# Moving the expert-output combine from the start of the next layer to the end of the same layer, with its semaphores and resets

A Trainium2 kernel in raw Bass, reviewed for correctness before it was run.

## The reference

~~~python
import math
import jax, jax.numpy as jnp
from jax import lax
import numpy as np
D_MODEL = 1024
BATCH = 1
SEQ = 512
DEPTH = 2
D_MIX = D_MODEL
SSD_HEADS = 8
SSD_HEAD_DIM = 64
SSD_WIDTH = SSD_HEADS * SSD_HEAD_DIM
SSD_GROUPS = 2
SSD_STATE = 128
SSD_CONV = 4
SSD_CHUNK = 128
SSD_CONV_DIM = SSD_WIDTH + 2 * SSD_GROUPS * SSD_STATE
MLA_HEADS = 4
MLA_Q_LORA = 256
MLA_KV_LORA = 128
MLA_NOPE = 64
MLA_ROPE = 32
MLA_V = 64
MLA_QK = MLA_NOPE + MLA_ROPE
MLA_WIDTH = MLA_HEADS * MLA_V
ROPE_BASE = 10000.0
MOBA_HEADS = 4
MOBA_HEAD_DIM = 64
MOBA_WIDTH = MOBA_HEADS * MOBA_HEAD_DIM
MOBA_BLOCK = 256
MOBA_TOPK = 3
Q_BLOCK = 128
REL_BUCKETS = 32
REL_MAX_DIST = 128
N_EXPERTS = 16
N_EXPERT_GROUPS = 4
EXPERTS_PER_GROUP = N_EXPERTS // N_EXPERT_GROUPS
TOPK_GROUPS = 1
TOPK_EXPERTS = 2
D_EXPERT = 512
EPS = 1e-6
IN_SIZES = (SSD_WIDTH, SSD_CONV_DIM, SSD_HEADS, MLA_Q_LORA, MLA_KV_LORA, MLA_ROPE, MOBA_WIDTH, MOBA_WIDTH, MOBA_WIDTH)
N_IN = sum(IN_SIZES)
kernel_name = "hybrid_ssd_mla_moba_moe_block"
def _rms(x):
    xf = x.astype(jnp.float32)
    return (xf * lax.rsqrt(jnp.mean(xf * xf, axis=-1, keepdims=True) + EPS)).astype(x.dtype)
def rms_norm(x, g):
    return _rms(x) * g
def rope(x):
    s, d = x.shape[1], x.shape[-1]
    half = d // 2
    inv = ROPE_BASE ** (-2.0 * jnp.arange(half, dtype=jnp.float32) / d)
    ang = jnp.arange(s, dtype=jnp.float32)[:, None] * inv[None, :]
    cos = jnp.cos(ang)[None, :, None, :]
    sin = jnp.sin(ang)[None, :, None, :]
    x1, x2 = x[..., :half], x[..., half:]
    return jnp.concatenate([x1 * cos - x2 * sin, x1 * sin + x2 * cos], axis=-1).astype(x.dtype)
def rel_bucket(n):
    max_exact = REL_BUCKETS // 2
    nf = jnp.maximum(n, max_exact).astype(jnp.float32)
    large = max_exact + (jnp.log(nf / max_exact) / math.log(REL_MAX_DIST / max_exact)
                         * (REL_BUCKETS - max_exact)).astype(jnp.int32)
    large = jnp.minimum(large, REL_BUCKETS - 1)
    return jnp.where(n < max_exact, n, large)
def causal_depthwise_conv(x, w, b):
    k, ch = w.shape
    y = lax.conv_general_dilated(x, w[:, None, :], window_strides=(1,), padding=[(k - 1, 0)],
                                 dimension_numbers=("NWC", "WIO", "NWC"), feature_group_count=ch)
    return y + b
def ssd_mixer(z, xbc, dt_raw, conv_w, conv_b, dt_bias, a_log, d_skip, norm_g):
    bsz, s, _ = z.shape
    g, r, p, n, L = SSD_GROUPS, SSD_HEADS // SSD_GROUPS, SSD_HEAD_DIM, SSD_STATE, SSD_CHUNK
    nc = s // L
    xbc = jax.nn.silu(causal_depthwise_conv(xbc, conv_w, conv_b))
    xs = xbc[..., :SSD_WIDTH].reshape(bsz, nc, L, g, r, p)
    bm = xbc[..., SSD_WIDTH:SSD_WIDTH + g * n].reshape(bsz, nc, L, g, n)
    cm = xbc[..., SSD_WIDTH + g * n:].reshape(bsz, nc, L, g, n)
    dt = jax.nn.softplus((dt_raw + dt_bias).astype(jnp.float32)).reshape(bsz, nc, L, g, r)
    a = -jnp.exp(a_log.astype(jnp.float32)).reshape(g, r)
    a_cum = jnp.cumsum(dt * a, axis=2)
    xdt = xs * dt[..., None]
    causal = jnp.tril(jnp.ones((L, L), dtype=bool))[None, None, :, :, None, None]
    seg = a_cum[:, :, :, None] - a_cum[:, :, None, :]
    decay = jnp.exp(jnp.where(causal, seg, -jnp.inf))
    cb = jnp.einsum("bclgn,bcsgn->bclsg", cm, bm)
    y_diag = jnp.einsum("bclsgr,bcsgrp->bclgrp", cb[..., None] * decay, xdt)
    to_end = jnp.exp(a_cum[:, :, -1:] - a_cum)
    states = jnp.einsum("bclgn,bclgrp->bcgrpn", bm, xdt * to_end[..., None])
    chunk_decay = jnp.exp(a_cum[:, :, -1])
    def step(h, inp):
        st, dc = inp
        return h * dc[..., None, None] + st, h
    h0 = jnp.zeros((bsz, g, r, p, n), states.dtype)
    _, h_prev = lax.scan(step, h0, (jnp.moveaxis(states, 1, 0), jnp.moveaxis(chunk_decay, 1, 0)))
    h_prev = jnp.moveaxis(h_prev, 0, 1)
    y_off = jnp.einsum("bclgn,bcgrpn->bclgrp", cm, h_prev) * jnp.exp(a_cum)[..., None]
    y = y_diag + y_off + xs * d_skip.reshape(g, r)[:, :, None]
    y = y.reshape(bsz, s, SSD_WIDTH).astype(z.dtype) * jax.nn.silu(z)
    y = _rms(y.reshape(bsz, s, g, SSD_WIDTH // g)).reshape(bsz, s, SSD_WIDTH)
    return y * norm_g
def dense_causal_attention(q, k, v, scale):
    bsz, s, h, dk = q.shape
    nq = s // Q_BLOCK
    qb = jnp.moveaxis(q.reshape(bsz, nq, Q_BLOCK, h, dk), 1, 0)
    kpos = jnp.arange(s)
    def one_block(args):
        qi, i = args
        logits = jnp.einsum("bqhd,bkhd->bhqk", qi, k).astype(jnp.float32) * scale
        qpos = i * Q_BLOCK + jnp.arange(Q_BLOCK)
        logits = jnp.where(kpos[None, :] <= qpos[:, None], logits, -jnp.inf)
        pr = jax.nn.softmax(logits, axis=-1).astype(v.dtype)
        return jnp.einsum("bhqk,bkhd->bqhd", pr, v)
    out = lax.map(one_block, (qb, jnp.arange(nq)))
    return jnp.moveaxis(out, 0, 1).reshape(bsz, s, h * v.shape[-1])
def mla_mixer(cq, ckv, krope, q_norm_g, w_uq, kv_norm_g, w_ukv, q_gain, k_gain):
    bsz, s, _ = cq.shape
    q = (rms_norm(cq, q_norm_g) @ w_uq).reshape(bsz, s, MLA_HEADS, MLA_QK)
    kv = (rms_norm(ckv, kv_norm_g) @ w_ukv).reshape(bsz, s, MLA_HEADS, MLA_NOPE + MLA_V)
    k_nope, v = kv[..., :MLA_NOPE], kv[..., MLA_NOPE:]
    q = jnp.concatenate([q[..., :MLA_NOPE], rope(q[..., MLA_NOPE:])], axis=-1)
    k_pe = jnp.broadcast_to(rope(krope[:, :, None, :]), (bsz, s, MLA_HEADS, MLA_ROPE))
    k = jnp.concatenate([k_nope, k_pe], axis=-1)
    q = rms_norm(q, q_gain)
    k = rms_norm(k, k_gain)
    return dense_causal_attention(q, k, v, MLA_QK ** -0.5)
def moba_mixer(q, k, v, q_gain, k_gain, rel_bias):
    bsz, s, _ = q.shape
    h, d, blk = MOBA_HEADS, MOBA_HEAD_DIM, MOBA_BLOCK
    q = rms_norm(q.reshape(bsz, s, h, d), q_gain)
    k = rms_norm(k.reshape(bsz, s, h, d), k_gain)
    v = v.reshape(bsz, s, h, d)
    nb = -(-s // blk)
    pad = nb * blk - s
    kblk = jnp.pad(k, ((0, 0), (0, pad), (0, 0), (0, 0))).reshape(bsz, nb, blk, h, d)
    vblk = jnp.pad(v, ((0, 0), (0, pad), (0, 0), (0, 0))).reshape(bsz, nb, blk, h, d)
    kmean = jnp.mean(kblk, axis=2)
    nq = s // Q_BLOCK
    qb = q.reshape(bsz, nq, Q_BLOCK, h, d)
    k_sel = min(MOBA_TOPK, nb)
    scale = d ** -0.5
    bias_t = rel_bias.T
    hidx3 = jnp.arange(h)[None, :, None]
    hidx4 = jnp.arange(h)[None, :, None, None]
    offs = jnp.arange(blk)
    def per_batch(args):
        qb_b, kblk_b, vblk_b, kmean_b = args
        k_by_head = jnp.moveaxis(kblk_b, 2, 0)
        v_by_head = jnp.moveaxis(vblk_b, 2, 0)
        def per_chunk(args2):
            qi, ci = args2
            qpos = ci * Q_BLOCK + jnp.arange(Q_BLOCK)
            own = (ci * Q_BLOCK) // blk
            gate = jnp.einsum("qhd,nhd->qhn", qi, kmean_b).astype(jnp.float32)
            gate = jnp.where((jnp.arange(nb) < own)[None, None, :], gate, -jnp.inf)
            top_val, top_idx = lax.top_k(gate, k_sel)
            valid = jnp.isfinite(top_val)
            gk = k_by_head[hidx3, top_idx]
            gv = v_by_head[hidx3, top_idx]
            sel = jnp.einsum("qhd,qhksd->qhks", qi, gk).astype(jnp.float32) * scale
            sel_dist = jnp.maximum(qpos[:, None, None, None] - (top_idx[..., None] * blk + offs), 0)
            sel = sel + bias_t[hidx4, rel_bucket(sel_dist)]
            sel = jnp.where(valid[..., None], sel, -jnp.inf)
            own_k = lax.dynamic_index_in_dim(kblk_b, own, axis=0, keepdims=False)
            own_v = lax.dynamic_index_in_dim(vblk_b, own, axis=0, keepdims=False)
            own_l = jnp.einsum("qhd,shd->qhs", qi, own_k).astype(jnp.float32) * scale
            dist = qpos[:, None] - (own * blk + offs)[None, :]
            own_l = own_l + jnp.moveaxis(bias_t[:, rel_bucket(jnp.maximum(dist, 0))], 0, 1)
            own_l = jnp.where((dist >= 0)[:, None, :], own_l, -jnp.inf)
            logits = jnp.concatenate([sel.reshape(Q_BLOCK, h, k_sel * blk), own_l], axis=-1)
            pr = jax.nn.softmax(logits, axis=-1).astype(v.dtype)
            p_sel = pr[..., :k_sel * blk].reshape(Q_BLOCK, h, k_sel, blk)
            p_own = pr[..., k_sel * blk:]
            return jnp.einsum("qhks,qhksd->qhd", p_sel, gv) + jnp.einsum("qhs,shd->qhd", p_own, own_v)
        return lax.map(per_chunk, (qb_b, jnp.arange(nq)))
    out = lax.map(per_batch, (qb, kblk, vblk, kmean))
    return out.reshape(bsz, s, h * d)
def moe_ffn(x, router_w, router_bias, w_gate, w_up, w_down):
    bsz, s, dm = x.shape
    t = x.reshape(-1, dm)
    scores = jax.nn.sigmoid((t @ router_w).astype(jnp.float32))
    biased = scores + router_bias.astype(jnp.float32)
    grp = biased.reshape(-1, N_EXPERT_GROUPS, EXPERTS_PER_GROUP)
    group_score = jnp.sum(lax.top_k(grp, 2)[0], axis=-1)
    _, gidx = lax.top_k(group_score, TOPK_GROUPS)
    gmask = jnp.sum(jax.nn.one_hot(gidx, N_EXPERT_GROUPS, dtype=jnp.float32), axis=-2) > 0
    emask = jnp.repeat(gmask, EXPERTS_PER_GROUP, axis=-1)
    _, eidx = lax.top_k(jnp.where(emask, biased, -jnp.inf), TOPK_EXPERTS)
    w = jnp.take_along_axis(scores, eidx, axis=-1)
    w = w / jnp.sum(w, axis=-1, keepdims=True)
    gates = jnp.sum(jax.nn.one_hot(eidx, N_EXPERTS, dtype=jnp.float32) * w[..., None], axis=-2).astype(t.dtype)
    out = jnp.zeros_like(t)
    for e in range(N_EXPERTS):
        hid = jax.nn.silu(t @ w_gate[e]) * (t @ w_up[e])
        out = out + gates[:, e:e + 1] * (hid @ w_down[e])
    return out.reshape(bsz, s, dm)
def setup_inputs(seed: int = 0) -> dict:
    key = jax.random.key(seed)
    ks = jax.random.split(key, 32)
    f32 = jnp.float32
    def nrm(k, shape, scale):
        return jax.random.normal(k, shape, f32) * scale
    def gain(k, shape):
        return 1.0 + 0.1 * jax.random.normal(k, shape, f32)
    dt = jnp.exp(jax.random.uniform(ks[9], (DEPTH, SSD_HEADS), f32, math.log(1e-3), math.log(1e-1)))
    return {
        "x": nrm(ks[0], (BATCH, SEQ, D_MODEL), 1.0),
        "c": nrm(ks[1], (BATCH, D_MODEL), 1.0),
        "ada_w": nrm(ks[2], (DEPTH, D_MODEL, 6 * D_MODEL), 0.5 * D_MODEL ** -0.5),
        "ada_b": nrm(ks[3], (DEPTH, 6 * D_MODEL), 0.02),
        "norm_mix_g": gain(ks[4], (DEPTH, D_MODEL)),
        "norm_ffn_g": gain(ks[5], (DEPTH, D_MODEL)),
        "w_in": nrm(ks[6], (DEPTH, D_MODEL, N_IN), D_MODEL ** -0.5),
        "ssd_conv_w": nrm(ks[7], (DEPTH, SSD_CONV, SSD_CONV_DIM), SSD_CONV ** -0.5),
        "ssd_conv_b": nrm(ks[8], (DEPTH, SSD_CONV_DIM), 0.02),
        "ssd_dt_bias": dt + jnp.log(-jnp.expm1(-dt)),
        "ssd_a_log": jnp.log(jax.random.uniform(ks[10], (DEPTH, SSD_HEADS), f32, 1.0, 16.0)),
        "ssd_d": gain(ks[11], (DEPTH, SSD_HEADS)),
        "ssd_norm_g": gain(ks[12], (DEPTH, SSD_WIDTH)),
        "mla_q_norm_g": gain(ks[13], (DEPTH, MLA_Q_LORA)),
        "mla_w_uq": nrm(ks[14], (DEPTH, MLA_Q_LORA, MLA_HEADS * MLA_QK), MLA_Q_LORA ** -0.5),
        "mla_kv_norm_g": gain(ks[15], (DEPTH, MLA_KV_LORA)),
        "mla_w_ukv": nrm(ks[16], (DEPTH, MLA_KV_LORA, MLA_HEADS * (MLA_NOPE + MLA_V)), MLA_KV_LORA ** -0.5),
        "mla_q_gain": gain(ks[17], (DEPTH, MLA_QK)),
        "mla_k_gain": gain(ks[18], (DEPTH, MLA_QK)),
        "mla_out_g": gain(ks[19], (DEPTH, MLA_WIDTH)),
        "moba_q_gain": gain(ks[20], (DEPTH, MOBA_HEAD_DIM)),
        "moba_k_gain": gain(ks[21], (DEPTH, MOBA_HEAD_DIM)),
        "moba_out_g": gain(ks[22], (DEPTH, MOBA_WIDTH)),
        "rel_bias": nrm(ks[23], (REL_BUCKETS, MOBA_HEADS), 0.5),
        "w_out": nrm(ks[24], (DEPTH, D_MIX, D_MODEL), D_MIX ** -0.5),
        "router_w": nrm(ks[25], (D_MODEL, N_EXPERTS), D_MODEL ** -0.5),
        "router_bias": nrm(ks[26], (N_EXPERTS,), 0.01),
        "moe_w_gate": nrm(ks[27], (DEPTH, N_EXPERTS, D_MODEL, D_EXPERT), D_MODEL ** -0.5),
        "moe_w_up": nrm(ks[28], (DEPTH, N_EXPERTS, D_MODEL, D_EXPERT), D_MODEL ** -0.5),
        "moe_w_down": nrm(ks[29], (DEPTH, N_EXPERTS, D_EXPERT, D_MODEL), D_EXPERT ** -0.5),
    }
def reference(x, c, ada_w, ada_b, norm_mix_g, norm_ffn_g, w_in, ssd_conv_w, ssd_conv_b, ssd_dt_bias,
              ssd_a_log, ssd_d, ssd_norm_g, mla_q_norm_g, mla_w_uq, mla_kv_norm_g, mla_w_ukv, mla_q_gain,
              mla_k_gain, mla_out_g, moba_q_gain, moba_k_gain, moba_out_g, rel_bias, w_out, router_w,
              router_bias, moe_w_gate, moe_w_up, moe_w_down):
    split_at = np.cumsum(IN_SIZES)[:-1].tolist()
    c_act = jax.nn.silu(c)
    for l in range(DEPTH):
        mod = (c_act @ ada_w[l] + ada_b[l])[:, None, :]
        sh_m, sc_m, g_m, sh_f, sc_f, g_f = jnp.split(mod, 6, axis=-1)
        hm = rms_norm(x, norm_mix_g[l]) * (1.0 + sc_m) + sh_m
        proj = hm @ w_in[l]
        z, xbc, dt_raw, cq, ckv, krope, mq, mk, mv = jnp.split(proj, split_at, axis=-1)
        y_ssd = ssd_mixer(z, xbc, dt_raw, ssd_conv_w[l], ssd_conv_b[l], ssd_dt_bias[l], ssd_a_log[l],
                          ssd_d[l], ssd_norm_g[l])
        y_mla = rms_norm(mla_mixer(cq, ckv, krope, mla_q_norm_g[l], mla_w_uq[l], mla_kv_norm_g[l],
                                   mla_w_ukv[l], mla_q_gain[l], mla_k_gain[l]), mla_out_g[l])
        y_moba = rms_norm(moba_mixer(mq, mk, mv, moba_q_gain[l], moba_k_gain[l], rel_bias), moba_out_g[l])
        y = jnp.concatenate([y_ssd, y_mla, y_moba], axis=-1) @ w_out[l]
        x = x + g_m * y
        hf = rms_norm(x, norm_ffn_g[l]) * (1.0 + sc_f) + sh_f
        x = x + g_f * moe_ffn(hf, router_w, router_bias, moe_w_gate[l], moe_w_up[l], moe_w_down[l])
    return x
_drawn_inputs = setup_inputs
def setup_inputs(seed=0):
    import zlib
    import numpy as np
    out = dict(_drawn_inputs(seed))
    spreads = {}
    factors = {'ssd_conv_b': 3.75, 'mla_q_gain': 2.685, 'mla_k_gain': 3.075, 'moba_q_gain': 3.334}
    for name, (base, spread) in spreads.items():
        noise = np.random.default_rng([zlib.crc32(name.encode()), seed]).standard_normal(out[name].shape)
        drawn = base * np.exp(spread * noise) if base else spread * noise
        out[name] = __import__('jax').numpy.asarray(drawn.astype(out[name].dtype))
    for name, factor in factors.items():
        out[name] = (out[name] * factor).astype(out[name].dtype)
    return out
~~~

## The kernel before

This version passed the check below.

Parts that the change does not touch are left out, as marked.

~~~python
from contextlib import ExitStack
import numpy as np
import concourse.bass as bass
from concourse import mybir
F32 = mybir.dt.float32
F32R = mybir.dt.float32r
I32 = mybir.dt.int32
ACT = mybir.ActivationFunctionType
ALU = mybir.AluOpType
AX = mybir.AxisListType
P = 128
S, D, DEPTH = 512, 1024, 2
T = S // P
KD = D // P
NH, HP, NST = 8, 64, 128
NIN = 2728
MH, DQ, DN, DR, DV = 4, 96, 64, 32, 64
NE, DE = 16, 512
NOV = 7
NTL = NE + 1
NT = 24
EPS = 1e-6
NEG = -1e30
MAXD = S - 1
Z0, DT0, CQ0, CKV0, KR0, MQ0, MK0, MV0, NPROJ = 0, 512, 520, 776, 904, 936, 1192, 1448, 1704
C_ID, C_TRI, C_NEG, C_STR, C_ONE, C_MASK = 0, 128, 256, 384, 512, 640
C_COS, C_SIN = 1152, 1216
C_EPS, C_REV4, C_REV16, C_IOTA16, C_IOTA7, C_UP = 1280, 1281, 1285, 1301, 1317, 1324
C_IOTA = C_UP + 33
C_TOK = C_IOTA + P
C_HALF = C_TOK + T * NT
C_FIRST = C_HALF + 1
C_N = C_FIRST + T
# ... lines 34 to 73 left out
class Counted:
    def __init__(self, eng, sem):
        self.eng, self.sem, self.n = eng, sem, 0
    def __call__(self, ins):
        ins.then_inc(self.sem, 1)
        self.n += 1
        self.eng.wait_ge(self.sem, self.n)
def trunk(nc, A, out, cpack, bucket_oh, relv, hf_rows, y_rows, mod_rows):
    ctx = ExitStack()
    address = {}
    def sb(name, shape, dt=F32):
        address[name] = -(-nc.sbuf_base // 32) * 32
        return ctx.enter_context(nc.sbuf_tensor(name, shape, dt))
    sems = []
    def sem(name):
        sems.append(ctx.enter_context(nc.semaphore(name)))
# ... lines 90 to 122 left out
    XB = 516
# ... lines 124 to 189 left out
    IN_ORDER = (3, 1, 2, 0, 4, 5)
# ... lines 191 to 236 left out
    ps = [ctx.enter_context(nc.psum_tensor(f"ps{n}", [P, 512], F32)) for n in range(8)]
# ... lines 238 to 364 left out
    y_ps = sem("expert_out_in_psum")
    y_ev = sem("expert_out_scaled")
    yw = [sem(f"expert_out_stored{n}") for n in range(2)]
    turn = sem("further_tile_turn")
    ov_w = sem("further_weights_loaded")
    ov_g = sem("further_tokens_gathered")
    ov_xp = sem("further_tokens_transposed")
    ov_xe = sem("further_tokens_out")
    ov_gu = sem("further_gate_up_in_psum")
    ov_si = sem("further_silu_done")
    ov_hd = sem("further_hidden_done")
    ov_hp = sem("further_hidden_transposed")
    ov_he = sem("further_hidden_out")
    ov_yp = sem("further_out_in_psum")
    ov_ye = sem("further_out_scaled")
    ov_x = sem("further_tiles_added")
    cb_ps = sem("over_tile_by_token_in_psum")
    cdn = sem("token_tile_combined")
    first, last = sems[0].num, sems[-1].num
    assert last - first == len(sems) - 1
    cg = [sem(f"choices_gathered{n}") for n in range(T)]
    all_sems = range(first, sems[-1].num + 1)
    assert all_sems[-1] - first == len(sems) - 1
    start_bufs = [slots[3], slots[4], actT[:, :, :].rearrange("p a b -> p (a b)"), slots[2]]
    FURTHER = (slots[0], actT[:, :, :].rearrange("p a b -> p (a b)"), slots[2])
    def first_ada(sp, b):
        src = A["ada_w"][0:1, :, 512 * b:512 * b + 512].rearrange("l (k p) n -> p (l k) n", p=P)
        sp.dma_start(start_bufs[b].rearrange("p (k n) -> p k n", k=KD), src).then_inc(first_ada_ld[b], 16)
    def load_first_in(sp, layer):
        b, w = IN_ORDER[0], min(512, NIN - 512 * IN_ORDER[0])
        src = A["w_in"][bass.ds(layer, 1), :, 512 * b:512 * b + w].rearrange("l (k p) n -> p (l k) n", p=P)
        sp.dma_start(slots[1][:, 0:KD * w].rearrange("p (k n) -> p k n", k=KD), src
                     ).then_inc(next_in0, 16)
    def load_mix_gain(sp, layer):
        sp.dma_start(gain[:], A["norm_mix_g"][bass.ds(layer, 1)].broadcast_to([P, D])).then_inc(next_g, 16)
    first_raw, first_lo = slots[1], slots_r[1]
    first_hi = view(8192, 4096, of=work_r)
    def first_in_hi(a):
        a.wait_ge(next_in0, 16)
        for half in range(2):
            cols = slice(2048 * half, 2048 * half + 2048)
# ... lines 406 to 416 left out
    bias_rows = view(13312, MH, 640)
    with nc.Block() as block:
        @block.sync
        def _(sp):
            sp.dma_start(cst[:], cpack).then_inc(par, 16)
# ... lines 422 to 438 left out
            sp.wait_ge(slot_ld[0], 48)
        @block.tensor
        def _(pe):
            def first_ada_block(b, bank):
# ... lines 443 to 448 left out
            def first_ada_total(j, bank):
                pe.wait_ge(ada_sm, KD * (j + 1))
                pe.matmul(ps[bank][:, :], ones, start_acc[j], start=True, stop=True).then_inc(ada_ps, 1)
            pe.wait_ge(par, 16)
            pe.wait_ge(modb_ld, 16)
# ... lines 454 to 456 left out
            pe.wait_ge(gain_ld, 16)
            pe.wait_ge(vch, 1)
            for h in range(MH):
                w = sml[0:33, h:h + 1].to_broadcast([33, P])
                pe.matmul(ps[h][:, :], w, one_hot[:, 0:512], start=True, stop=True)
                pe.matmul(ps[4][:, P * h:P * h + P], w, one_hot[:, 512:640], start=True, stop=True).then_inc(acc_ps, 1)
            first_ada_total(0, 7)
            first_ada_block(2, 5)
            pe.wait_ge(ach, 3)
            first_ada_total(1, 0)
        @block.vector
        def _(v):
            def first_ada_sum(j, b):
                acc, w = start_acc[j], start_bufs[b].rearrange("p (k n) -> p k n", k=KD)
                v.wait_ge(first_ada_ld[b], 16)
                for k in range(KD):
                    if k:
                        v.wait_ge(ada_sm, KD * j + k)
                        ins = v.scalar_tensor_tensor(acc, w[:, k, :], csil[:, k:k + 1], acc, ALU.mult, ALU.add)
                    else:
                        ins = v.tensor_scalar(acc, w[:, 0, :], csil[:, 0:1], None, ALU.mult)
                    ins.then_inc(ada_sm, 1)
            def first_ada_out(n, b, bank):
                v.wait_ge(ada_ps, n + 1)
# ... lines 481 to 483 left out
            v.wait_ge(gain_ld, 16)
            v.tensor_copy(sml[32:33, 0:4], work[32:33, 12928:12932]).then_inc(vch, 1)
            v.wait_ge(par, 16)
            v.tensor_copy(ident16, ident)
# ... lines 488 to 511 left out
    RING = {("in", b): 1 - i % 2 for i, b in enumerate(IN_ORDER)}
    RING.update({("mla", 0): 2, ("out", 0): 1, ("out", 1): 2})
    NADA, NEARLY = 12, 8
    ADA_AFTER = {6: 0, 10: 1, 14: 2, 16: 3, 18: 4, 20: 5, 22: 6}
    ADA_LATE = {18: 8, 22: 9}
    ADA_ADDS = KD + 1
    HEADS = [6, 7, 4, 5, 0, 1, 2, 3]
# ... lines 519 to 560 left out
    DQK = [DQ] * MH + [HP] * MH
    o_col = [CQ0 + DV * h for h in range(MH)] + [MQ0 + HP * h for h in range(MH)]
    y_col = [0, 128, 256, 384, CQ0, CQ0 + 128, MQ0, MQ0 + 128]
    Y_ORDER = (0, 1, 2, 6, 7, 3, 4, 5)
    Y_EARLY = 6
    FIRST_Y = 24
# ... lines 567 to 570 left out
    with nc.Fori(0, DEPTH) as L:
        def at_layer(ap, names="a n"):
            return ap[bass.ds(L, 1)]
        with nc.Block() as block:
# ... lines 575 to 580 left out
            def _(sp):
# ... lines 582 to 672 left out
                load_expert(1, 1, 0)
                sp.wait_ge(wo_ev, 8)
                sp.wait_ge(xss, 2 * T)
                load_expert(4, 1, 1)
# ... lines 677 to 715 left out
            def _(pe):
                def bank_free(n):
                    if n >= 2:
                        kind = groups[n - 2][0]
                        pe.wait_ge({"in": win_ev, "out": wo_ev}[kind], out_before(n - 1, kind))
                def ada_total(m, bank):
                    pe.wait_ge(*ada_total_ready(m))
                    if m >= 2:
                        pe.wait_ge(ada_row, m - 1)
                    pe.matmul(bank[:, :], ones, ada_acc[m % 2], start=True, stop=True).then_inc(ada_ps, 1)
                def to_columns(t):
                    pe.wait_ge(hrow_dn, t + 1)
# ... lines 728 to 788 left out
                pe.matmul(ps[2][:, 0:32], tri, dta, start=True, stop=True)
                pe.matmul(ps[2][:, 32:64], ones, dta, start=True, stop=True).then_inc(cum_ps, 1)
                pe.wait_ge(c_nm, 1)
                pe.wait_ge(ada_row, NEARLY - 1)
# ... lines 793 to 892 left out
                def scores(n):
# ... lines 894 to 904 left out
                    pe.matmul(score_bank(n)[:, 0:P * (t + 1)], qT[0:d, h % 2, P * t:P * t + P],
                              kT[0:d, h % 2, 0:P * (t + 1)], start=True, stop=True).then_inc(s_ps, 1)
                def turn_p(n):
                    t = n % T
# ... lines 909 to 1018 left out
                pv(8 * T - 1)
                def out_products(b, t, ks, opens=False, closes=False):
                    n = group_no[("out", b, t)]
                    for k in ks:
# ... lines 1023 to 1077 left out
                def turn_x(e, odd):
                    pe.wait_ge(gat[odd], 8 * (e + 1) if odd else 8 * (e + 2))
                    for j in range(2):
# ... lines 1081 to 1083 left out
                        tr.then_inc(xt_ps, 1)
                def gate_up(e, odd, first=False):
                    pe.wait_ge(xl_dn, 2 * e + 2)
                    if not first:
                        pe.wait_ge(hid_dn, e)
                    for j in range(2):
                        pe.wait_ge(w_lo, 4 * e + (2 + 2 * j))
                        w = slots_r[3 * odd + j].rearrange("p (k n) -> p k n", k=KD)
                        for k in range(KD):
                            hi, lo, xh, xl = hi_chunk(j, k), w[:, k, :], xeT_r[:, k, :], xeL[:, k, :]
                            pe.matmul(ps[j][:, :], xl, hi, start=k == 0, stop=False)
                            pe.matmul(ps[j][:, :], xh, lo, start=False, stop=False)
                            mm = pe.matmul(ps[j][:, :], xh, hi, start=False, stop=k == KD - 1)
                        mm.then_inc(gu_ps, 1)
                def turn_h(e):
# ... lines 1099 to 1101 left out
                    tr.then_inc(ht_ps, 1)
                def down(e, odd, first=False):
                    n = 3 * odd + 2
                    pe.wait_ge(ht_ev, e + 1)
                    pe.wait_ge(hl_lo, e + 1)
                    if not first:
                        pe.wait_ge(y_ev, 2 * e)
                    pe.wait_ge(*expert_loaded(e, odd, 2))
                    lo_ = slots_r[n].rearrange("p (k n) -> p k n", k=4)
                    for b in range(2):
                        cols = slice(512 * b, 512 * b + 512)
                        for m, (k0, k1, buf) in enumerate(down_high(e)):
# ... lines 1114 to 1116 left out
                            for k in range(k0, k1):
                                pe.matmul(ps[6 + b][:, :], hT_lo[:, k, :], hi_[:, k - k0, cols], start=k == 0, stop=False)
                                pe.matmul(ps[6 + b][:, :], hT_r[:, k, :], lo_[:, k, cols], start=False, stop=False)
                                mm = pe.matmul(ps[6 + b][:, :], hT_r[:, k, :], hi_[:, k - k0, cols],
                                               start=False, stop=k == 3)
                        mm.then_inc(y_ps, 1)
                keep_warm(20)
                pe.wait_ge(tab_sb, 3)
                turn_x(0, 0)
                keep_warm(4)
                gate_up(0, 0, first=True)
                turn_x(1, 1)
                turn_h(0)
                for e in range(1, NTL):
                    gate_up(e, e % 2)
                    if e + 1 < NTL:
                        turn_x(e + 1, (e + 1) % 2)
                    down(e - 1, (e - 1) % 2, first=e == 1)
                    turn_h(e)
                pe.wait_ge(pos_dn, 2)
                nov = pe.value_load(ctl[0:1, 0:1], min_val=0, max_val=NOV)
                down(NTL - 1, (NTL - 1) % 2)
                def by_token(b, t):
                    return pe.matmul(ps[2 * t + b][:, :], over_hot[:, t, :], ysb[:, 0, 512 * b:512 * b + 512],
                                     start=True, stop=True)
                with pe.If(nov > 1):
                    pe.wait_ge(y_ev, 2 * NTL)
                    with pe.Fori(0, NOV - 1) as i:
                        with pe.If(nov > i + 1):
                            for b in range(2):
                                for t in range(T):
# ... lines 1148 to 1164 left out
                                tr = pe.transpose(ps[4][:, P * k:P * k + P], hid[:, P * k:P * k + P], ident)
                            tr.then_inc(ov_hp, 1)
                            pe.wait_ge(ov_he, i + 1)
                            w = FURTHER[2].rearrange("p (k n) -> p k n", k=4)
                            for b in range(2):
                                for k in range(4):
                                    mm = pe.matmul(ps[6 + b][:, :], hT[:, k, :], w[:, k, 512 * b:512 * b + 512],
                                                   start=k == 0, stop=k == 3)
                            mm.then_inc(ov_yp, 1)
                            pe.wait_ge(ov_ye, i + 1)
                for b in range(2):
                    pe.wait_ge(y_ev, 2 * (NTL - 1) + b + 1)
                    for t in range(T):
                        by_token(b, t).then_inc(cb_ps, 1)
            @block.scalar
            def _(a):
                step = Counted(a, ach)
                def x_squares(t, after_w_out):
                    a.wait_ge(*((wo_ev, 2 * t + 2) if after_w_out else (cdn, t + 1)))
                    if t:
                        a.wait_ge(xss, t + (T if after_w_out else 0))
                    a.activation(view(4096, D) if after_w_out else square, x[:, t, :], ACT.Square,
                                 accum_out=ss_x[:, t:t + 1]).then_inc(xss, 1)
                def in_weights_hi(i):
                    if i:
                        a.wait_ge(*in_loaded(IN_ORDER[i]))
                    for half in range(2):
                        raw, _, hi = in_part(IN_ORDER[i], half)
                        if i == 1 and half == 0:
                            a.wait_ge(hrow_dn, 2)
                        if i == 2 and half == 0:
                            a.wait_ge(zero_wr, 16)
                        if i == 1 and half == 1:
                            a.wait_ge(hrow_dn, T)
                        a.activation(hi, raw, ACT.Copy).then_inc(in_w_hi, 1)
                def columns_out(base, t):
                    for j in range(2):
# ... lines 1202 to 1211 left out
                for t in range(T):
                    if t == T - 1:
                        row_block_out(0, 0, 0)
                    x_squares(t, False)
                    columns_out(0, t)
                in_weights_hi(1)
# ... lines 1218 to 1241 left out
                for i, b in enumerate(IN_ORDER):
                    for t in range(T):
                        n = group_no[("in", b, t)]
                        a.wait_ge(acc_ps, n + 1)
                        if b in (1, 2):
                            a.activation(xbcT[:, 4 * (b - 1) + t, 3:3 + S], ps[n % 2][:, :], ACT.Copy).then_inc(win_ev, 1)
                        elif b == 0:
                            a.activation(proj[:, t, 0:512], ps[n % 2][:, :], ACT.Silu).then_inc(win_ev, 1)
                        elif n:
                            row_block_out(n, i, t)
                        if t == T - 1 and i + 2 < len(IN_ORDER):
                            load_in(a, i + 2)
                        if n == T:
# ... lines 1255 to 1258 left out
                        if n in ADA_AFTER:
                            ada_row_out(ADA_AFTER[n], ps[6 + ADA_AFTER[n] % 2])
                        if t == 1 and 1 <= i < len(IN_ORDER) - 1:
                            in_weights_hi(i + 1)
                        if n == 15:
# ... lines 1264 to 1383 left out
                OUT_HIGH = {17: (0, 0), 22: (0, 1), 24: (1, 0), 25: (1, 1)}
# ... lines 1385 to 1408 left out
                for q in range(Y_EARLY, KD):
                    y_high(q)
                def weights_hi(e, odd, parts, first=False):
                    for m in parts:
                        j, k0, k1, buf = hi_parts[m]
# ... lines 1414 to 1432 left out
                def x_out(e):
                    for j in range(2):
                        a.wait_ge(xt_ps, 2 * e + (1 + j))
                        a.activation(xeT_r[:, 4 * j:4 * j + 4, :],
                                     ps[2 + j][:, :].rearrange("p (k n) -> p k n", k=4), ACT.Copy).then_inc(xt_ev, 1)
                def silu(e, first=False):
                    a.wait_ge(gu_ps, 2 * e + 1)
                    if not first:
# ... lines 1441 to 1445 left out
                def down_hi(e, odd):
                    a.wait_ge(*expert_loaded(e, odd, 2))
                    if e == NTL - 1:
                        a.wait_ge(gu_ps, 2 * NTL)
                    elif e:
                        a.wait_ge(y_ps, 2 * e)
                    for m, (k0, k1, buf) in enumerate(down_high(e)):
                        if e == 0 and m == 2:
                            a.wait_ge(pos_dn, 2)
                        a.activation(buf, slots[3 * odd + 2][:, 1024 * k0:1024 * k1], ACT.Copy).then_inc(d_hi, 1)
                def expert_turn(e, odd, first=False):
                    silu(e, first)
                    weights_hi(e + 1, 1 - odd, (0, 1))
                    x_out(e + 1)
# ... lines 1460 to 1463 left out
                for e in range(NTL - 1):
                    expert_turn(e, e % 2, first=e == 0)
                a.wait_ge(pos_dn, 2)
                nov = a.value_load(ctl[0:1, 0:1], min_val=0, max_val=NOV)
# ... lines 1468 to 1471 left out
                first_in_hi(a)
                with a.If(nov > 1):
                    with a.Fori(0, NOV - 1) as i:
                        with a.If(nov > i + 1):
                            a.wait_ge(ov_xp, i + 1)
                            a.activation(xeT[:, 0:4, :], ps[2][:, :].rearrange("p (k n) -> p k n", k=4), ACT.Copy)
# ... lines 1478 to 1482 left out
                            a.activation(hT, ps[4][:, :].rearrange("p (k n) -> p k n", k=4), ACT.Copy).then_inc(ov_he, 1)
            @block.vector
            def _(v):
                step = Counted(v, vch)
                def bc(ap, *shape):
                    return ap.to_broadcast([P, *shape])
# ... lines 1489 to 1514 left out
                def w_out_add(t, b):
# ... lines 1516 to 1518 left out
                    if n >= 2:
                        v.wait_ge(wo_ev, n - 1)
                    step(v.tensor_tensor(ws[:, n % 2, :], ps[group_no[("out", b, t)] % 2][:, :],
                                         mod[:, 2 * D + 512 * b:2 * D + 512 * b + 512], ALU.mult))
                    v.tensor_tensor(x_, x_, ws[:, n % 2, :], ALU.add).then_inc(wo_ev, 1)
                def h_low(t):
                    for j in range(2):
                        v.wait_ge(h_ev, 2 * t + j + 1)
                        v.tensor_tensor(hL[:, 4 * j:4 * j + 4, P * t:P * t + P],
                                        h_bank(0, t, j)[:, :].rearrange("p (k n) -> p k n", k=4),
                                        actT_r[:, 4 * j:4 * j + 4, P * t:P * t + P].bitcast(F32), ALU.subtract
                                        ).then_inc(hl_dn, 1)
                def in_weights_lo(i):
                    for half in range(2):
                        raw, lo, hi = in_part(IN_ORDER[i], half)
                        v.wait_ge(in_w_hi, 2 * i + half - 1)
                        v.tensor_tensor(lo, raw, hi.bitcast(F32), ALU.subtract).then_inc(in_w_lo, 1)
                def h_gain(n, scale):
                    g_ = mod[:, D * scale:D * scale + D]
                    v.wait_ge(gain_ld, 16 * (n - 1))
                    v.scalar_tensor_tensor(g_, g_, 1.0, gain[:], ALU.add, ALU.mult).then_inc(g_used, 1)
                    v.wait_ge(g_used, T + n - 1)
                    return g_
                def mixer_rows(combine):
                    g_ = mod[:, D:2 * D]
                    def chosen_added(t, j):
                        if combine:
                            if j == 0:
                                v.wait_ge(cg[t], 32)
                            else:
                                v.wait_ge(vch, step.n)
                            ins = v.scalar_tensor_tensor(x[:, t, :], chosen[:, 2 * t + j, :], w12[:, j, t:t + 1],
                                                         x[:, t, :], ALU.mult, ALU.add)
                        elif j:
                            ins = v.memset(turn_mark[:], 0)
                        else:
                            return
                        if j:
                            ins.then_inc(cdn, 1)
                        else:
                            step(ins)
                    chosen_added(0, 0)
                    chosen_added(0, 1)
                    for t in range(T):
                        v.wait_ge(cdn, t + 1)
                        if t:
                            v.wait_ge(hrow_dn, t)
                        v.tensor_tensor(x_scaled, x[:, t, :], g_, ALU.mult).then_inc(g_used, 1)
                        if t < T - 1:
                            chosen_added(t + 1, 0)
                        v.wait_ge(xrs, t + 1)
                        v.wait_ge(g_used, t + 1)
                        if t >= 2:
                            v.wait_ge(h_ps, 2 * (t - 1))
                        v.scalar_tensor_tensor(h_row(0, t), x_scaled, rs_x[:, t:t + 1], mod[:, 0:D], ALU.mult, ALU.add
                                               ).then_inc(hrow_dn, 1)
                        if t < T - 1:
                            chosen_added(t + 1, 1)
                        h_low(t)
                def ffn_rows():
                    v.wait_ge(modb_ld, 32)
                    g_ = h_gain(2, 4)
                    w_out_add(0, 0)
                    w_out_add(0, 1)
                    by_k = "p (q k) -> p k q"
                    for t in range(T):
                        if t < T - 1:
                            w_out_add(t + 1, 0)
                        v.wait_ge(wo_ev, 2 * t + 2)
                        if t:
                            v.wait_ge(hrow_dn, T + 2 * t)
                        step(v.tensor_tensor(h_scaled, x[:, t, :], g_, ALU.mult))
                        v.wait_ge(xrs, T + t + 1)
                        for j in range(2):
                            half = slice(4 * j, 4 * j + 4)
                            v.scalar_tensor_tensor(h_row(T, t).rearrange("p (k q) -> p k q", k=KD)[:, half, :],
                                                   h_scaled.rearrange(by_k, k=KD)[:, half, :], rs_x[:, t:t + 1],
                                                   mod[:, 3 * D:4 * D].rearrange(by_k, k=KD)[:, half, :],
                                                   ALU.mult, ALU.add).then_inc(hrow_dn, 1)
                        if t < T - 1:
                            w_out_add(t + 1, 1)
                vch0 = step.n
                with v.If(L > 0):
                    mixer_rows(True)
                vch1 = step.n
                with v.If(L < 1):
                    mixer_rows(False)
                    v.memset(turn_mark[:], 0).then_inc(vch, vch1 - vch0)
                    v.wait_ge(vch, vch1)
                in_weights_lo(1)
                v.wait_ge(pcol_sb, 1)
                v.memset(xbcT[:, :, 0:3], 0.0).then_inc(pads, 1)
                v.wait_ge(pads, 2)
                def conv(f):
                    v.wait_ge(win_ev, T + f + 1)
                    if f >= 2:
                        v.wait_ge(silu_dn, f - 1)
                    y_ = yt[:, f % 2, :]
                    step(v.tensor_scalar(y_, xbcT[:, f, 3:3 + S], pcol[:, 24 + f:25 + f], pcol[:, 32 + f:33 + f],
                                         ALU.mult, ALU.add))
                    for k in (2, 1, 0):
                        ins = v.scalar_tensor_tensor(y_, xbcT[:, f, k:k + S], pcol[:, 8 * k + f:8 * k + f + 1], y_,
                                                     ALU.mult, ALU.add)
                        if k:
                            step(ins)
                        else:
                            ins.then_inc(conv_dn, 1)
                ada_sum(0)
                conv(0)
# ... lines 1628 to 1967 left out
                gf = mod[:, 5 * D:6 * D]
                def hidden(e, first=False):
                    v.wait_ge(sil, e + 1)
                    v.wait_ge(gu_ps, 2 * e + 2)
                    if not first:
                        v.wait_ge(ht_ps, e)
                    v.tensor_tensor(hid, ps[1][:, :], sg, ALU.mult).then_inc(hid_dn, 1)
                def y_out(e, odd, first=False, halves=(0, 1)):
                    if not first:
                        v.wait_ge(yw[odd], 8 * (e - 1) if odd else 8 * e)
                    for b in halves:
# ... lines 1979 to 1981 left out
                def x_low(e):
                    for j in range(2):
                        v.wait_ge(xt_ev, 2 * e + (1 + j))
                        v.tensor_tensor(xeL[:, 4 * j:4 * j + 4, :], ps[2 + j][:, :].rearrange("p (k n) -> p k n", k=4),
                                        xeT_r[:, 4 * j:4 * j + 4, :].bitcast(F32),
                                        ALU.subtract).then_inc(xl_dn, 1)
                def expert_turn(e, odd, first=False):
                    weights_lo(e + 1, 1 - odd, (0, 1))
                    hidden(e, first)
                    x_low(e + 1)
                    weights_lo(e + 1, 1 - odd, (2, 3))
# ... lines 1993 to 2006 left out
                for e in range(NTL - 1):
                    expert_turn(e, e % 2, first=e == 0)
                    if e:
                        y_out(e - 1, (e - 1) % 2, first=e <= 2)
                    hidden_low(e)
                    down_lo(e, e % 2)
                v.wait_ge(pos_dn, 2)
                nov = v.value_load(ctl[0:1, 0:1], min_val=0, max_val=NOV)
                def slot_tokens(n):
                    v.tensor_tensor(over_hot, bc(cst[:, C_IOTA:C_IOTA + P].unsqueeze(1), T, P),
                                    bc(over_tok[:, n, :].unsqueeze(2), T, P), ALU.is_equal)
                def add_by_token(n, b, t):
                    x_ = x[:, t, 512 * b:512 * b + 512]
                    return v.scalar_tensor_tensor(x_, ps[2 * t + b][:, :], over_w[:, t, n:n + 1], x_, ALU.mult, ALU.add)
# ... lines 2021 to 2027 left out
                e = NTL - 1
                first_in_lo(v, 0, 2 * (len(IN_ORDER) - 1))
                y_out(e, e % 2, halves=(0,))
                first_in_lo(v, 1, 2 * (len(IN_ORDER) - 1))
                y_out(e, e % 2, halves=(1,))
                v.wait_ge(next_b, 16)
                mix_gain(v)
                with v.If(nov > 1):
                    for n in range(1, NOV):
                        with v.If(nov > n):
                            for b in range(2):
                                for t in range(T):
                                    v.wait_ge(cb_ps, 2 * T * (n - 1) + T * b + t + 1)
                                    ins = add_by_token(n - 1, b, t)
                            ins.then_inc(ov_x, 1)
                            v.wait_ge(ov_si, n)
                            v.tensor_tensor(hid, ps[1][:, :], sg, ALU.mult).then_inc(ov_hd, 1)
                            v.wait_ge(ov_hd, n)
                            slot_tokens(n)
                            v.wait_ge(ov_x, n)
                            v.tensor_copy(over_w[:, :, 0:1], over_w[:, :, n:n + 1])
                            v.wait_ge(ov_yp, n)
                            v.tensor_tensor(ysb[:, 0, 0:512], ps[6][:, :], gf[:, 0:512], ALU.mult)
                            v.tensor_tensor(ysb[:, 0, 512:1024], ps[7][:, :], gf[:, 512:1024], ALU.mult).then_inc(ov_ye, 1)
                            v.wait_ge(cb_ps, 2 * T * (n + 1))
                for b in range(2):
                    for t in range(T):
                        v.wait_ge(cb_ps, T * b + t + 1)
                        add_by_token(0, b, t)
            @block.gpsimd
            def _(g):
                step = Counted(g, gch)
                def rstd(dst, src, width, done):
                    step(g.tensor_scalar(dst, src, 1.0 / width, EPS, ALU.mult, ALU.add))
                    g.tensor_tensor(dst, dst, cst[:, C_HALF:C_HALF + 1].to_broadcast(list(dst.shape)), ALU.pow
                                    ).then_inc(done, 1)
                def gather_chosen():
                    for t in range(T):
                        for j in range(2):
                            g.indirect_dma_start(out=chosen[:, 2 * t + j, :], out_offset=None, in_=y_rows,
                                                 in_offset=bass.IndirectOffsetOnAxis(ap=pos_i[:, j, t:t + 1], axis=0)
                                                 ).then_inc(cg[t], 16)
                for t in range(T):
                    g.wait_ge(xss, t + 1)
                    rstd(rs_x[:, t:t + 1], ss_x[:, t:t + 1], D, xrs)
                step(g.memset(zeros, 0.0))
                y3_ = y_rows.rearrange("(p n) d -> p n d", n=NT)[:, NE:NT, :]
# ... lines 2075 to 2124 left out
                def rope(h):
# ... lines 2126 to 2134 left out
                    step(g.tensor_tensor(x1, ta, tb, ALU.subtract))
                    ins = g.tensor_tensor(x2, tc, td, ALU.add)
                    if h < MH:
                        step(ins)
                    else:
                        ins.then_inc(kr_dn, 1)
                g.wait_ge(hrs, 1)
                g.wait_ge(*ada_added(NEARLY - 2, 1))
# ... lines 2143 to 2199 left out
                    if e >= 4:
                        g.wait_ge(y_ev, 2 * (e - 4) + 2)
                        g.dma_start(yv[e - 4], ysb[:, e % 2, :]).then_inc(yw[e % 2], 16)
                g.wait_ge(pos_dn, 2)
                nov = g.value_load(ctl[0:1, 0:1], min_val=0, max_val=NOV)
                g.wait_ge(row_st[2], 16)
                g.wait_ge(xt_ev, 2 * NTL)
                g.wait_ge(gu_ps, 2 * (NTL - 1))
                with g.If(nov > 1):
                    g.wait_ge(y_ps, 2 * NTL)
                    g.memset(turn_mark[:], 0).then_inc(turn, 1)
                    for i in range(1, NOV):
                        with g.If(nov > i):
                            gather(xg[:, 1, :], slot_idx[:, NE + i:NE + i + 1], ov_g)
                            g.wait_ge(ov_ye, i)
                            g.memset(turn_mark[:], 0).then_inc(turn, 1)
                g.wait_ge(yw[0], 8 * NE)
                g.wait_ge(yw[1], 8 * NE)
                g.sem_clear(range(cg[0].num, cg[-1].num + 1))
                g.dma_reset(range(first, cg[-1].num + 1))
                gather_chosen()
        nc.all_engine_barrier(sems_to_clear=range(first, last + 1))
    with nc.Block() as block:
        @block.vector
        def _(v):
            for t in range(T):
                v.wait_ge(cg[t], 32)
                v.scalar_tensor_tensor(x[:, t, :], chosen[:, 2 * t, :], w12[:, 0, t:t + 1], x[:, t, :], ALU.mult, ALU.add
                                       ).then_inc(vch, 1)
                v.wait_ge(vch, t + 1)
                v.scalar_tensor_tensor(x[:, t, :], chosen[:, 2 * t + 1, :], w12[:, 1, t:t + 1], x[:, t, :],
                                       ALU.mult, ALU.add).then_inc(cdn, 1)
        @block.sync
        def _(sp):
            for t in range(T):
                sp.wait_ge(cdn, t + 1)
                sp.dma_start(out[0, P * t:P * t + P, :], x[:, t, :]).then_inc(par, 16)
            sp.wait_ge(par, 16 * T)
    ctx.close()
_INS = ["x", "c", "ada_w", "ada_b", "norm_mix_g", "norm_ffn_g", "w_in", "ssd_conv_w", "ssd_conv_b", "ssd_dt_bias",
        "ssd_a_log", "ssd_d", "ssd_norm_g", "mla_q_norm_g", "mla_w_uq", "mla_kv_norm_g", "mla_w_ukv", "mla_q_gain",
        "mla_k_gain", "mla_out_g", "moba_q_gain", "moba_k_gain", "moba_out_g", "rel_bias", "w_out", "router_w",
        "router_bias", "moe_w_gate", "moe_w_up", "moe_w_down"]
def kernel(**inputs):
    import concourse.bacc as _bacc
    from concourse.bass_utils import run_bass_kernel_spmd as _run
    nc = _bacc.Bacc("TRN2", target_bir_lowering=False, num_devices=1)
    arrays, aps = {}, {}
    for name in _INS:
        a = np.ascontiguousarray(inputs[name])
        arrays[f"in_{name}"] = a
        aps[name] = nc.dram_tensor(f"in_{name}", a.shape, mybir.dt.from_np(a.dtype), kind="ExternalInput").ap()
    cpack, bucket_oh = shape_constants()
    arrays["shape_constants"], arrays["bucket_one_hot"] = cpack, bucket_oh
    cp = nc.dram_tensor("shape_constants", cpack.shape, F32, kind="ExternalInput").ap()
    bo = nc.dram_tensor("bucket_one_hot", bucket_oh.shape, F32, kind="ExternalInput").ap()
    out = nc.dram_tensor("out", (1, S, D), F32, kind="ExternalOutput").ap()
    relv = nc.dram_tensor("bias_by_distance", (P, MH, 640), F32, kind="Internal").ap()
    hf_rows = nc.dram_tensor("ffn_rows", (S, D), F32, kind="Internal").ap()
    y_rows = nc.dram_tensor("expert_rows", (P * NT, D), F32, kind="Internal").ap()
    mod_rows = nc.dram_tensor("modulation_rows", (DEPTH + 1, 6 * D), F32, kind="Internal").ap()
# ... lines 2261 to 2264 left out
~~~

## The change

The two chosen expert rows per token are now added into `x` at the end of the layer body that gathered them, instead of during the next layer's mixer rows or in a closing block. The next layer then starts from a finished `x`, so `mixer_rows` needs no per-layer branches and `x_squares` needs no wait on the combine. The gather semaphores `cg` join the range cleared by the loop barrier. GpSimd waits for its own gathers before it resets the DMA state, and the final block only stores `x`.

~~~diff
--- before.py
+++ after.py
@@ -379,13 +379,12 @@
     ov_ye = sem("further_out_scaled")
     ov_x = sem("further_tiles_added")
     cb_ps = sem("over_tile_by_token_in_psum")
     cdn = sem("token_tile_combined")
+    cg = [sem(f"choices_gathered{n}") for n in range(T)]
     first, last = sems[0].num, sems[-1].num
     assert last - first == len(sems) - 1
-    cg = [sem(f"choices_gathered{n}") for n in range(T)]
-    all_sems = range(first, sems[-1].num + 1)
-    assert all_sems[-1] - first == len(sems) - 1
+    all_sems = range(first, last + 1)
     start_bufs = [slots[3], slots[4], actT[:, :, :].rearrange("p a b -> p (a b)"), slots[2]]
     FURTHER = (slots[0], actT[:, :, :].rearrange("p a b -> p (a b)"), slots[2])
     def first_ada(sp, b):
         src = A["ada_w"][0:1, :, 512 * b:512 * b + 512].rearrange("l (k p) n -> p (l k) n", p=P)
@@ -1179,9 +1178,10 @@
             @block.scalar
             def _(a):
                 step = Counted(a, ach)
                 def x_squares(t, after_w_out):
-                    a.wait_ge(*((wo_ev, 2 * t + 2) if after_w_out else (cdn, t + 1)))
+                    if after_w_out:
+                        a.wait_ge(wo_ev, 2 * t + 2)
                     if t:
                         a.wait_ge(xss, t + (T if after_w_out else 0))
                     a.activation(view(4096, D) if after_w_out else square, x[:, t, :], ACT.Square,
                                  accum_out=ss_x[:, t:t + 1]).then_inc(xss, 1)
@@ -1538,43 +1538,20 @@
                     v.wait_ge(gain_ld, 16 * (n - 1))
                     v.scalar_tensor_tensor(g_, g_, 1.0, gain[:], ALU.add, ALU.mult).then_inc(g_used, 1)
                     v.wait_ge(g_used, T + n - 1)
                     return g_
-                def mixer_rows(combine):
+                def mixer_rows():
                     g_ = mod[:, D:2 * D]
-                    def chosen_added(t, j):
-                        if combine:
-                            if j == 0:
-                                v.wait_ge(cg[t], 32)
-                            else:
-                                v.wait_ge(vch, step.n)
-                            ins = v.scalar_tensor_tensor(x[:, t, :], chosen[:, 2 * t + j, :], w12[:, j, t:t + 1],
-                                                         x[:, t, :], ALU.mult, ALU.add)
-                        elif j:
-                            ins = v.memset(turn_mark[:], 0)
-                        else:
-                            return
-                        if j:
-                            ins.then_inc(cdn, 1)
-                        else:
-                            step(ins)
-                    chosen_added(0, 0)
-                    chosen_added(0, 1)
                     for t in range(T):
-                        v.wait_ge(cdn, t + 1)
                         if t:
                             v.wait_ge(hrow_dn, t)
                         v.tensor_tensor(x_scaled, x[:, t, :], g_, ALU.mult).then_inc(g_used, 1)
-                        if t < T - 1:
-                            chosen_added(t + 1, 0)
                         v.wait_ge(xrs, t + 1)
                         v.wait_ge(g_used, t + 1)
                         if t >= 2:
                             v.wait_ge(h_ps, 2 * (t - 1))
                         v.scalar_tensor_tensor(h_row(0, t), x_scaled, rs_x[:, t:t + 1], mod[:, 0:D], ALU.mult, ALU.add
                                                ).then_inc(hrow_dn, 1)
-                        if t < T - 1:
-                            chosen_added(t + 1, 1)
                         h_low(t)
                 def ffn_rows():
                     v.wait_ge(modb_ld, 32)
                     g_ = h_gain(2, 4)
@@ -1596,16 +1573,9 @@
                                                    mod[:, 3 * D:4 * D].rearrange(by_k, k=KD)[:, half, :],
                                                    ALU.mult, ALU.add).then_inc(hrow_dn, 1)
                         if t < T - 1:
                             w_out_add(t + 1, 1)
-                vch0 = step.n
-                with v.If(L > 0):
-                    mixer_rows(True)
-                vch1 = step.n
-                with v.If(L < 1):
-                    mixer_rows(False)
-                    v.memset(turn_mark[:], 0).then_inc(vch, vch1 - vch0)
-                    v.wait_ge(vch, vch1)
+                mixer_rows()
                 in_weights_lo(1)
                 v.wait_ge(pcol_sb, 1)
                 v.memset(xbcT[:, :, 0:3], 0.0).then_inc(pads, 1)
                 v.wait_ge(pads, 2)
@@ -2052,9 +2022,16 @@
                             v.wait_ge(cb_ps, 2 * T * (n + 1))
                 for b in range(2):
                     for t in range(T):
                         v.wait_ge(cb_ps, T * b + t + 1)
-                        add_by_token(0, b, t)
+                        ins = add_by_token(0, b, t)
+                ins.then_inc(cdn, 1)
+                for t in range(T):
+                    v.wait_ge(cg[t], 32)
+                    for j in range(2):
+                        v.wait_ge(cdn, 1 + 2 * t + j)
+                        v.scalar_tensor_tensor(x[:, t, :], chosen[:, 2 * t + j, :], w12[:, j, t:t + 1], x[:, t, :],
+                                               ALU.mult, ALU.add).then_inc(cdn, 1)
             @block.gpsimd
             def _(g):
                 step = Counted(g, gch)
                 def rstd(dst, src, width, done):
@@ -2214,26 +2191,17 @@
                             g.wait_ge(ov_ye, i)
                             g.memset(turn_mark[:], 0).then_inc(turn, 1)
                 g.wait_ge(yw[0], 8 * NE)
                 g.wait_ge(yw[1], 8 * NE)
-                g.sem_clear(range(cg[0].num, cg[-1].num + 1))
-                g.dma_reset(range(first, cg[-1].num + 1))
                 gather_chosen()
+                for t in range(T):
+                    g.wait_ge(cg[t], 32)
+                g.dma_reset(range(first, last + 1))
         nc.all_engine_barrier(sems_to_clear=range(first, last + 1))
     with nc.Block() as block:
-        @block.vector
-        def _(v):
-            for t in range(T):
-                v.wait_ge(cg[t], 32)
-                v.scalar_tensor_tensor(x[:, t, :], chosen[:, 2 * t, :], w12[:, 0, t:t + 1], x[:, t, :], ALU.mult, ALU.add
-                                       ).then_inc(vch, 1)
-                v.wait_ge(vch, t + 1)
-                v.scalar_tensor_tensor(x[:, t, :], chosen[:, 2 * t + 1, :], w12[:, 1, t:t + 1], x[:, t, :],
-                                       ALU.mult, ALU.add).then_inc(cdn, 1)
         @block.sync
         def _(sp):
             for t in range(T):
-                sp.wait_ge(cdn, t + 1)
                 sp.dma_start(out[0, P * t:P * t + P, :], x[:, t, :]).then_inc(par, 16)
             sp.wait_ge(par, 16 * T)
     ctx.close()
 _INS = ["x", "c", "ada_w", "ada_b", "norm_mix_g", "norm_ffn_g", "w_in", "ssd_conv_w", "ssd_conv_b", "ssd_dt_bias",
~~~

## The check

The check is the build for the chip, then a run in the instruction-level simulator with its race detector on. The run must end, and the outputs must be finite and agree with the reference within bounds. The ways it can end:

A. it passes
B. a data race: two accesses to the same memory (SBUF, PSUM or DRAM) that nothing orders, a PSUM bank conflict among them
C. a semaphore race: a wait that different increments can meet, or an increment or clear that is not ordered with a wait and can change what the wait sees
D. deadlock or hang: instructions wait on each other for ever, whether the build finds the cycle, the simulator stops, or the run times out
E. NaN or inf turns up in an output or on the way
F. wrong values: finite, but they differ from the reference by more than the check allows
G. a read of memory that was never written or still holds another tile's data, or an access out of bounds
H. the build refuses the kernel: no space, an operand or instruction that the hardware rules do not allow, or a check of the builder such as low-precision accumulation
I. the chip stops the program with an error

## The review, before the run

**`cdn` counts.** The vector engine's last `add_by_token(0, b, t)` carries `ins.then_inc(cdn, 1)`, giving 1. The combine then waits for `1 + 2 * t + j` and adds one each time. The waits are 1, 2, ..., 8 and the final value is 9. Each in-place update of `x[:, t, :]` therefore waits for the previous one, and the first waits for the over-tile additions, which run earlier on the same in-order engine. Nobody waits for 9. The loop-end `all_engine_barrier` drains the engines before clearing `cdn`, so that increment is ordered with the clear.

**`cg` counts.** `gather_chosen` issues two gathers per `t`, each adding 16, and both engines wait for the full 32. The semaphores are now created before `last` is taken, so `range(first, last + 1)` clears them every trip, after the vector and GpSimd waits. Each trip starts from 0. `all_sems` covers the same numbers as before.

**`dma_reset` against the vector's waits.** GpSimd may reach `g.dma_reset(range(first, last + 1))` while the vector has not yet passed `v.wait_ge(cg[t], 32)`. If the reset changed semaphore values, this would be a race. The old code ran the same reset over `yw[0]` after its own wait for 128. Meanwhile the vector's `y_out(16)` could still be waiting for `8 * e` = 128 on it, and that version passed. The old code also needed a separate `sem_clear` for `cg`, so the reset does not zero values. All GpSimd gathers and stores are complete when it runs.

**`chosen`.** The gather starts at the same point as before, behind the same `xt_ev`, `gu_ps` and `yw` waits. Formerly the rows had to survive into the next trip, and now they are consumed sooner. Later reuse of that memory can only become safer.

**`w12`.** It was read after a barrier and is now read in the trip that writes it. If the vector wrote it, the `cdn` wait follows. If GpSimd wrote it with a completed step, the gather is issued later and `cg` carries the order. The writer is in left-out lines, so this rests partly on inference.

**Removed wait in `x_squares`.** The only ordering it gave beyond the combine concerned earlier rows. For t ≥ 1, `columns_out(0, t - 1)` comes first on ScalarE and depends on the vector's row t-1, so that order remains. For t = 0 the barrier orders `x`. Layer 0's old vector path also read `x` without a load wait, so the start phase already covers the load.

**`mixer_rows`.** `x_scaled` is reused after `hrow_dn` ≥ t. The `g_used` values are still t+1, so `h_gain`'s `T + n - 1` stays right. `xrs` and `h_ps` are unchanged.

**`vch`.** Both old branches added 4, and building the first advanced `step.n` by 4. Now neither happens, so the counter and semaphore still agree. Only a hard-coded `vch` number in another engine would break, and none is visible in the layer body.

**Deadlock.** The vector's new waits need the gathers. The gathers need the stores of tiles 0 to 15, whose `y_ev` increments come earlier in the vector's program. With `nov > 1`, GpSimd needs `ov_ye`, also earlier. There is no cycle. A leftover `cdn` wait at the start of a layer in left-out code would hang, but none is visible.

**Final block.** `x` is complete at the barrier. `par` is cleared there and counts four stores to 64.

**Numerics.** The terms and their order of addition are the same: over-tile rows, first choice, second choice. No shape, dtype or PSUM bank changes.

The place that deserves least trust is the end-of-layer handoff among `gather_chosen`, the reset, and the vector's reads of `chosen` and `w12`.

Chances: A 87%, B 4%, C 3%, D 3%, E 0.5%, F 1%, G 0.5%, H 0.5%, I 0.5%.

Forecast: A.

## The result

The version passed the check.

## An earlier try

An earlier version of this change failed with a semaphore race:

~~~text
SemaphoreRace: Pool (I-7370) drains, which waits for semaphore $121 further_rows_zeroed to reach 32, the software DGE's count for the DMAs it queued on it, but the semaphore is at 16 after being decremented or cleared without a dma_reset: on hardware Pool is still waiting (dma_reset the semaphore before clearing it).
~~~

From that version to this one:

~~~diff
--- before.py
+++ after.py
@@ -2187,18 +2187,21 @@
                     g.memset(turn_mark[:], 0).then_inc(turn, 1)
                     for i in range(1, NOV):
                         with g.If(nov > i):
                             gather(xg[:, 1, :], slot_idx[:, NE + i:NE + i + 1], ov_g)
                             g.wait_ge(ov_ye, i)
                             g.memset(turn_mark[:], 0).then_inc(turn, 1)
                 g.wait_ge(yw[0], 8 * NE)
                 g.wait_ge(yw[1], 8 * NE)
                 gather_chosen()
+                for t in range(T):
+                    g.wait_ge(cg[t], 32)
+                g.dma_reset(range(first, last + 1))
         nc.all_engine_barrier(sems_to_clear=range(first, last + 1))
     with nc.Block() as block:
         @block.sync
         def _(sp):
             for t in range(T):
                 sp.dma_start(out[0, P * t:P * t + P, :], x[:, t, :]).then_inc(par, 16)
             sp.wait_ge(par, 16 * T)
     ctx.close()
 _INS = ["x", "c", "ada_w", "ada_b", "norm_mix_g", "norm_ffn_g", "w_in", "ssd_conv_w", "ssd_conv_b", "ssd_dt_bias",
~~~

## Which parts matter

Each of these was run through the same check:

- the change without its part at lines 383 to 387 (from `first, last = sems[0].num, sems[-1].num`) of the kernel before: failed with a data race ("RaceCondition: Single-core race (core 0) / READ(work) without proper synchronization with prior op WRITE(work) that updates choices_gathered0 to 48, but this READ only waited on choices_gathered0 >= 32. The prior op is SDMA packets on SWDGE queue 0 (qPoolDynamic) engines 0,1,2,3,4,5,6,7,8,9,10,11,12,13,14,15 (#90 on engine 0). / Prior Instruction I-7333 :  PL DMACopy out=[dt.float32@work_set:[[20480, 128], [1, 1024]]] in=[dt.float32@expert_rows_set:[[1024, 3072], [1, 1024]], dt.int32@pos_i_set:[[8, 128], [1, 1]], R[Pool_last_index_7331]] queue=qPoolDynam")
- the change without its part at lines 2218 to 2235 (from `g.sem_clear(range(cg[0].num, cg[-1].num + 1))`) of the kernel before: deadlocked ("DeadlockException: Deadlock detected! / simulate(): machine quiescent with 13 timeline(s) still parked — deadlock: /   core 0 I-7401: parked on SemWait { wait: SyncWait { sync_type: semaphore, id: 249, ant_name: Some("choices_gathered0"), wait_mode: sem_ge_imm, wait_value: Some(32), wait_reg: None }, receive_overhead_ns: 7 }")

## Why

**The gather semaphores must be cleared on every trip.** In the passing version `cg` is created before `first, last = sems[0].num, sems[-1].num`, so the loop-end `nc.all_engine_barrier(sems_to_clear=range(first, last + 1))` covers it. Each trip issues two gathers per `cg[t]`, 16 each, so `v.wait_ge(cg[t], 32)` means that both have landed.

The run without lines 383 to 387 shows the slip. There `cg` lies past `last`, so the loop-end barrier does not clear it, and the `sem_clear` is gone. The race message says a gather "updates choices_gathered0 to 48" while the read waited only for 32. That fits a second trip starting at 32: the old count already meets the wait, and the first gather raises it to 48 while the vector reads `chosen`.

**The reader must stand before the clear.** The vector waits on `cg` inside the loop body, before the barrier, and the closing block no longer reads it. The run without lines 2218 to 2235 kept three old things: the `sem_clear` and `dma_reset` before the gathers, the closing vector block, and the store's wait on `cdn`.

It stopped with I-7401 parked on `choices_gathered0` for 32. In code order the gathers come first, then the barrier that zeroes `cg`, then the closing block's `v.wait_ge(cg[t], 32)`. No gather follows, so that wait can never be met. Placing I-7401 in the closing block is an inference: its number is above that of the gather in the other run, and the loop's vector code is written before GpSimd's.

**The software DGE's counts must be reset before the clear.** The earlier try lacked `g.dma_reset(range(first, last + 1))` and the waits before it. Its error names `further_rows_zeroed`: the Pool drain expected 32 while the semaphore stood at 16. The likely reading is 16 per trip, with the semaphore cleared between trips and the DGE's count not. The barrier's clear alone is therefore not enough, and the message asks for a `dma_reset` before the clear.

The same fix added `g.wait_ge(cg[t], 32)` ahead of the reset, so the reset runs after the gathers have landed. No run separates those waits from the reset; the reset without them is not run.

**Order of the updates to `x`.** The last over-tile addition raises `cdn` to 1. The eight combine steps wait for 1 to 8 through `v.wait_ge(cdn, 1 + 2 * t + j)`, and each adds one, so `cdn` ends at 9. With a threshold one lower, an update of `x[:, t, :]` would not wait for the one before it. With one higher, the vector would wait for an increment that only a later instruction of its own could give. Neither is run.

**Counters elsewhere.** Either old branch raised `vch` by 4 when it ran, and building the first advanced `step.n` by 4; the second did not advance it again. Removing both leaves the count and its later waits equal. `g_used` still gains one per row tile, so `v.wait_ge(g_used, T + n - 1)` in `h_gain` still fits.

**Next trip's readers.** `x_squares` lost its wait on `cdn`, and the store lost `sp.wait_ge(cdn, t + 1)`. For the second trip's `x_squares` and for the store, the last write of `x` now precedes the barrier and the read follows it. The first trip reads the loaded `x`, whose load is in left-out lines. The sums keep their order: over tiles, first choice, second choice.

**Not settled.** The writer of `w12` is in left-out lines; only the pass with the race detector on shows that its reads are ordered. No run isolates the removed `x_squares` wait, the `cdn` chain or the `vch` change. The second partial run undid several pieces together, so it does not show what the place of the `dma_reset` does alone.

## On a chip

The run does not show a chip carrying out `dma_reset` while the vector engine may still be parked on a `cg` wait; nothing shown measures that. The wait itself is on firmer ground: the Trainium skill's page "DMA: Bandwidth & Descriptors" says that only the full count means all data has landed, and 32 is the full count for two gathers. For the reset, the tool message says that without it Pool would still be waiting on hardware.

## The review in hindsight

The forecast was right. The deciding steps were the `cg` count ("The semaphores are now created before `last` is taken") and the `cdn` chain counted from 1 to 9. The first part-out run confirms that the `cg` range matters.

One real gap: `dma_reset` was examined only as a danger to the vector's waits. The review never asked why the reset is needed beside the barrier's clear, though the earlier try failed exactly there. The remark "All GpSimd gathers and stores are complete when it runs" comes near it without saying what the reset does.

The step that the reset does not zero values was inferred from the old code, which passed with the same reset over `yw[0]` and used `sem_clear` beside it. The tool's words "dma_reset the semaphore before clearing it" fit that inference. The review also noted that `cg` is cleared every trip after the waits, but did not say that a `cg` wait left behind the barrier would hang; it said so only of a leftover `cdn` wait.

## What to carry to other kernels

When a semaphore is moved into the range that a loop barrier clears, move every wait for that trip's increments to before that barrier, and check that the range really contains it: left outside and not cleared in another way, an old count meets the second trip's wait, and a wait left behind the clear with no further increment to come never ends. If software-DGE DMAs increment semaphores in the range, wait for those DMAs and then `dma_reset` the semaphores before the clear, as here, since the DGE keeps its own count of what it queued. Wait for the full count of all DMAs in flight together on one semaphore before reading their data.
